# A change to a kernel

A Trainium2 kernel in Tile. Each change is traced through the code before it is run; then its result is given, and at the end why.

## The inputs

From the reference program:

~~~python
D_MODEL = 2048
BATCH = 1
SEQ = 256
DEPTH = 1
SGU_WIDTH = D_MODEL // 2
SGU_CHUNK = 128
SGU_GROUPS = 8
SGU_GROUP_DIM = SGU_WIDTH // SGU_GROUPS
HY_WIDTH = D_MODEL // 2
HY_ORDER = 2
HY_SHORT = 3
HY_EMB = 33
HY_BANDS = (HY_EMB - 1) // 2
HY_FILTER_HIDDEN = 64
HY_DIRS = 2
HY_DECAY_TARGET = 1e-2
HY_FAST_DECAY = 0.3
HY_SLOW_DECAY = 1.5
HY_FILTER_INIT_SCALE = 0.05
N_BRANCHES = 2
D_FF = 4 * D_MODEL
IN_WIDTH = 2 * SGU_WIDTH + (HY_ORDER + 1) * HY_WIDTH + N_BRANCHES * D_MODEL
N_MOD = 6
DEEPNORM_ALPHA = (2.0 * DEPTH) ** 0.25
DEEPNORM_BETA = (8.0 * DEPTH) ** -0.25
LN_EPS = 1e-5
DEPTH_2 = 2
N_MIXERS = 4
WIDTH = D_MODEL
EPS = 1e-6
CONV_WIDTH = 31
HG_HEAD_DIM = 128
HG_HEADS = WIDTH // HG_HEAD_DIM
HG_CHUNK = 64
DA_HEAD_DIM = 128
DA_HEADS = WIDTH // (2 * DA_HEAD_DIM)
DA_V_DIM = 2 * DA_HEAD_DIM
ROPE_THETA = 500000.0
ROPE_DIM = DA_HEAD_DIM // 4
Q_BLOCK = 128
FN_GROUPS = 8
FN_GROUP_DIM = WIDTH // FN_GROUPS
N_CONV = len(range(0, DEPTH_2, N_MIXERS))
def setup_inputs(seed=0):
    out = dict(first_inputs(seed))
    for name, value in second_inputs(seed + 1).items():
        if name != "x":
            out[name + "_2"] = value
    return out
def setup_inputs(seed=0):
    import zlib
    import numpy as np
    out = dict(_drawn_inputs(seed))
    spreads = {}
    factors = {'b_ada': 5.045,
     'b_in': 8.0,
     'sgu_ln_g': 8.0,
     'sgu_ln_b': 41.454,
     'sgu_b': 8.0,
     'hy_conv_b': 8.0,
     'hy_w1': 5.436,
     'hy_b1': 8.0,
     'hy_w2': 4.649,
     'hy_b2': 8.0,
     'hy_freq': 8.0,
     'hy_w3': 4.556,
     'b_o': 5.813,
     'b_m1': 8.0,
     'b_m2': 5.63,
     'conv_norm_2': 3.957,
     'conv_dw_b_2': 2.985,
     'conv_ln_g_2': 5.181,
     'conv_ln_b_2': 5.761,
     'hgrn_o_norm_2': 46.968,
     'hgrn_norm_2': 3.548,
     'hgrn_lb_fwd_2': 3.014,
     'hgrn_lb_bwd_2': 3.115}
    for name, (base, spread) in spreads.items():
        noise = np.random.default_rng([zlib.crc32(name.encode()), seed]).standard_normal(out[name].shape)
        drawn = base * np.exp(spread * noise) if base else spread * noise
        out[name] = __import__('jax').numpy.asarray(drawn.astype(out[name].dtype))
    for name, factor in factors.items():
        out[name] = (out[name] * factor).astype(out[name].dtype)
    return out
~~~

## The kernel

This version passes the check below. Parts that the changes do not touch are left out, as marked.

~~~python
import math
from collections import deque
import numpy as np
import concourse.bacc as bacc
import concourse.bass as bass
import concourse.tile as tile
from concourse import mybir
from concourse.bass_utils import run_bass_kernel_spmd
F32 = mybir.dt.float32
F32R = mybir.dt.float32r
I32 = mybir.dt.int32
U8 = mybir.dt.uint8
AF = mybir.ActivationFunctionType
OP = mybir.AluOpType
AX = mybir.AxisListType
PSUM = bass.MemoryType.PSUM
D = 2048
T = 256
KT = 16
ALPHA = float(2.0 ** 0.25)
TWO_PI = 2.0 * math.pi
C1 = 6.28125
C2 = float(np.float32(np.floor((TWO_PI - C1) * 2 ** 21) / 2 ** 21))
# ... lines 24 to 30 stand in the diff
    ("hgrn_norm", 16), ("lbf0", 16), ("lbf1", 16), ("lbb0", 16), ("lbb1", 16),
    ("o_norm", 1),
]
# ... lines 34 to 42 left out
ZH = [[16 + half * 4 + p * 8 + i for p in (2, 0, 1) for i in range(4)] for half in range(2)]
def spread(main, late, skip=0):
    out = main[:skip]
    main = main[skip:]
# ... lines 47 to 53 left out
def conv_order():
    out = []
    z = 0
    for j in range(16):
        out += [j, 16 + j]
        if ZFIRST <= j and z < 16 - ZTAIL:
            out.append(32 + z)
            z += 1
# ... lines 62 to 69 stand in the diff
        main.append(("w_br", j))
        if j + LEAD < 16:
            main += [("w_in", 40 + j + LEAD), ("w_in", 56 + j + LEAD)]
    main += [("w_o", j) for j in range(14)]
    plan += spread(main, ada[2] + ada[4] + ada[3], 2) + [("w_o", 14), ("w_o", 15)]
    main = []
    for c in range(4):
        main += [("w_m1", c * 16 + j) for j in range(16)]
        if c == 0:
            main = spread(main, ada[5], 2)
# ... lines 80 to 88 left out
class Kernel:
    def __init__(self, nc, tc, A, out):
        self.nc, self.tc, self.A, self.out = nc, tc, A, out
        self.side = deque()
        self.serial = deque()
        self.pre = []
    def col(self, name, j=0, n=1):
        o = OFF[name] + j
        return self.par[:, o:o + n]
    def start_stream(self):
        self.plan = make_plan()
        self.pos = 0
        self.mains = 0
        self.todo = deque(p for p in self.plan if p[0] != "w_ada")
        self.todo_ada = deque(p for p in self.plan if p[0] == "w_ada")
# ... lines 104 to 130 stand in the diff
        nc = self.nc
        src = w[:, half * 8:half * 8 + 8, :]
        t = self.hp.tile([128, 2, 8, 128], F32R, name="wh", tag="wh")
        nc.scalar.activation(t[:, 0], src, AF.Copy)
        nc.vector.tensor_tensor(t[:, 1], src, t[:, 0].bitcast(F32), op=OP.subtract)
        self.prepped.append((name, i, half, t))
# ... lines 137 to 141 left out
    def top_up(self, n):
        while self.mains < n and self.ready:
            self.prep()
    def take(self, name, i, half=0):
# ... lines 146 to 155 left out
    def add(self, gen):
        self.side.append(gen)
        return gen
# ... lines 159 to 174 left out
    def drain(self, gen):
        while gen in self.side:
# ... lines 177 to 183 left out
    def a8(self, pool=None):
        return (pool or self.ap).tile([128, 2048], F32, name="a8", tag="a8")
    def acts(self, n=2, pool=None):
        ts = [self.a8(pool).rearrange("p (k t) -> p k t", t=T) for _ in range(n)]
        return [ts[k // 8][:, k % 8, :] for k in range(8 * n)]
    def acts_r(self, n=2, pool=None):
        ts = [(pool or self.ap).tile([128, 8, T], F32R, name="a8", tag="a8", bufs=NA if pool is None else 2) for _ in range(n)]
        return [t[:, k, :] for t in ts for k in range(8)]
    def split_acts(self, n=2, pool=None):
        return list(zip(self.acts_r(n, pool), self.acts_r(n, pool)))
    def split(self, src, pair, eng=None, first=None):
# ... lines 195 to 200 left out
        (eng or nc.vector).tensor_tensor(lo, src, hi.bitcast(F32), op=OP.subtract)
    def mmt(self):
        return self.pm.tile([128, 512], F32, name="mm", tag="mm")
    def aux(self):
        return self.px.tile([128, 512], F32, name="aux", tag="aux")
    def tmp(self, n=256):
        return (self.tp if n == 256 else self.pa).tile([128, n], F32, name=f"t{n}", tag=f"t{n}", bufs=4)
    def mmk(self, out, w, k, act, start, stop):
        xh, xl = act
        mm = self.nc.tensor.matmul
# ... lines 211 to 213 left out
    def mm8(self, out, w, acts, start=True, stop=True):
        for k in range(8):
            self.mmk(out, w, k, acts[k], start and k == 0, stop and k == 7)
    def slots(self, keys, acts, evac, group=2, hold=0):
        keys = list(keys)
        g = min(group, len(keys))
        if g > 1:
            first = []
            while len(first) < g:
                self.adas()
                key = keys[len(first)]
                first.append((self.mmt(), [self.take(*key, h) for h in range(2)]))
            for k in range(16):
                for ps, w in first:
                    self.mmk(ps[:, :T], w[k // 8], k % 8, acts[k], k == 0, k == 15)
            self.top_up(NWH)
            held = [ps[:, :T] for ps, w in first]
            for i in range(g, g + hold):
                held.append(self.one(keys[i], acts))
            g += hold
            for i, ps in enumerate(held):
                evac(i, ps)
                if not hold:
                    self.tick()
        else:
# ... lines 239 to 247 stand in the diff
        self.adas()
        for half, out, acts in ((0, out0, acts0), (1, out1, acts1)):
            w = self.take(*key, half)
            for f in self.pre:
                f()
            self.pre = []
            self.top_up(NWH - 1)
# ... lines 255 to 291 stand in the diff
        nc = self.nc
        n = st["n"]
        st["n"] += 1
        sq = self.tmp()
        nc.scalar.activation(sq, y, AF.Square)
        new = ((y, sq) if st["mean"] else (sq,))
        if n == 0:
            st["first"] = new
        elif n < 15:
            if n == 1:
                st["acc"] = [self.tp.tile([128, 256], F32, name=f"sa{st['which']}{i}",
                                          tag=f"sa{st['which']}{i}", bufs=1) for i in range(len(new))]
            for i, a in enumerate(new):
                nc.gpsimd.tensor_tensor(st["acc"][i], st["acc"][i] if n > 1 else st["first"][i], a,
                                        op=OP.add)
# ... lines 307 to 314 left out
    def stats_sum(self, st, src, o):
# ... lines 316 to 319 left out
        for i, a in enumerate(src):
            for b in range(2):
                c = 4 * i + 2 * b + o
                self.nc.tensor.matmul(st["st"][:, c:c + 1], a[:, b * 128:b * 128 + 128],
                                      self.ones[:, 0:1], start=True, stop=True)
    def stat_fin(self, st, eps):
        nc = self.nc
# ... lines 327 to 335 stand in the diff
        if mean:
            nc.vector.tensor_tensor(v[:, 8:10], v[:, 4:6], v[:, 4:6], op=OP.mult)
            nc.vector.tensor_tensor(v[:, 10:12], v[:, 6:8], v[:, 8:10], op=OP.subtract)
            nc.vector.tensor_scalar(v[:, 12:14], v[:, 10:12], 0.0, eps, op0=OP.max, op1=OP.add)
        else:
            nc.vector.tensor_scalar(v[:, 12:14], v[:, 4:6], eps, None, op0=OP.add)
        nc.gpsimd.tensor_tensor(r[:, 0:2], v[:, 12:14], self.mhalf[:, 0:2], op=OP.pow)
        if mean:
            nc.vector.tensor_tensor(r[:, 2:4], v[:, 4:6], r[:, 0:2], op=OP.mult)
        dg = self.tp.tile([128, 4, 128], F32, name="dg", tag="dg", bufs=1)
        for i in range(n):
            nc.vector.tensor_scalar(dg[:, i, :], self.ident, r[:, i:i + 1], None, op0=OP.mult)
        bc = self.aux()
        for i in range(n):
            nc.tensor.matmul(bc[:, i * 128:i * 128 + 128], self.ones, dg[:, i, :], start=True,
                             stop=True)
        return bc
    def run(self):
        nc, tc, A = self.nc, self.tc, self.A
        import contextlib
        with contextlib.ExitStack() as es:
            cp = es.enter_context(tc.tile_pool(name="consts", bufs=1))
            self.wp = es.enter_context(tc.tile_pool(name="wp", bufs=NW))
            self.hp = es.enter_context(tc.tile_pool(name="hp", bufs=NWH))
            self.dp = es.enter_context(tc.tile_pool(name="dp", bufs=1, space=bass.MemoryType.DRAM))
            self.ap = es.enter_context(tc.tile_pool(name="ap", bufs=NA))
            self.tp = es.enter_context(tc.tile_pool(name="tp", bufs=4))
            self.pa = self.tp
            self.pm = es.enter_context(tc.tile_pool(name="pm", bufs=4, space=PSUM))
            self.px = es.enter_context(tc.tile_pool(name="px", bufs=3, space=PSUM))
# ... lines 366 to 386 stand in the diff
                self.phase_a2()
# ... lines 388 to 434 stand in the diff
    def lower_bounds(self):
        nc = self.nc
        L = self.lb
        o = OFF["lbf0"]
        assert OFF["lbf1"] == o + 16 and OFF["lbb0"] == o + 32 and OFF["lbb1"] == o + 48
        tab = self.par[:, o:o + 64].rearrange("p (d r j) -> p d r j", d=2, r=2)
        t0, t1 = tab[:, :, 0, :], tab[:, :, 1, :]
        def v(i):
            return L[:, i, :].rearrange("p (d j) -> p d j", d=2)
        tt = nc.vector.tensor_tensor
        tt(v(0), t0, t1, op=OP.max)
        tt(v(1), t0, v(0), op=OP.subtract)
        tt(v(2), t1, v(0), op=OP.subtract)
        nc.scalar.activation(v(1), v(1), AF.Exp)
        nc.scalar.activation(v(2), v(2), AF.Exp)
        tt(v(3), v(1), v(2), op=OP.add)
        nc.vector.reciprocal(v(4), v(3))
        tt(v(1), v(1), v(4), op=OP.mult)
        tt(v(2), v(2), v(4), op=OP.mult)
        tt(v(3), v(1), v(2), op=OP.add)
        tt(v(6), v(3), v(1), op=OP.subtract)
        nc.vector.tensor_scalar(v(7), v(6), -1.0, 1.0, op0=OP.mult, op1=OP.add)
# ... lines 457 to 545 stand in the diff
        nc.sync.dma_start(wt, self.A["sgwt"].rearrange("p (g q) -> p g q", g=8))
        s = self.A["sgu_b"]
        nc.sync.dma_start(b2, bass.AP(tensor=s.tensor, offset=s.offset, ap=[[0, 128], [128, 8], [1, 128]]))
        self.sgwt, self.sgb2 = wt, b2
        yield
        yield
        for g4 in range(2):
            ps = self.aux()
            nc.tensor.matmul(ps, self.ones, wt[:, g4 * 4:g4 * 4 + 4, :].rearrange("p g q -> p (g q)"),
                             start=True, stop=True)
            for g in range(g4 * 4, g4 * 4 + 4):
                nc.vector.scalar_tensor_tensor(
                    b2[:, g, :], ps[:, (g % 4) * 128:(g % 4) * 128 + 128],
                    self.col("sgu_ln_b", g), b2[:, g, :], op0=OP.mult, op1=OP.add)
            yield
    def phase_a1(self):
        nc, tc = self.nc, self.tc
# ... lines 563 to 569 stand in the diff
            nc.gpsimd.memset(z[:, 0:1], 0.0)
# ... lines 571 to 584 stand in the diff
                return
            def g():
                yield
                pt = self.aux()
                for b in range(2):
                    nc.tensor.transpose(pt[:, b * 128:b * 128 + 128], dst[:, b * 128:b * 128 + 128],
                                        self.ident)
                i = j % 4
                nc.scalar.activation(vx[:, part, :, i * 128:(i + 1) * 128],
                                     pt[:, :T].rearrange("p (b c) -> p b c", b=2), AF.Copy)
            self.add(g())
# ... lines 596 to 604 stand in the diff
            K = load_k(0)
            yield
            yield
            for n in range(2):
                Y = []
                kk, kd0 = K
                for f in range(2):
                    ur, us = self.aux(), self.aux()
# ... lines 613 to 617 left out
                    kd = kd0 if f == 0 else kr
                    y = self.pa.tile([128, 2, 512], F32, name="yy", tag="yy", bufs=2)
# ... lines 620 to 629 left out
                if n == 0:
                    K = load_k(1)
                yield
                if n == 0:
                    for b in range(2):
                        ps = self.aux()
                        s = slice(b * 128, b * 128 + 128)
                        q = 0
                        for f in range(2):
                            for r in range(2):
                                nc.tensor.matmul(ps, self.dft[:, 4 + 2 * r + f, s], Y[f][:, r, :],
                                                 start=q == 0, stop=q == 3)
                                q += 1
                        tt(vt[:, b, :], ps, xt[:, b, :], op=OP.mult)
# ... lines 644 to 649 stand in the diff
                        q = 0
                        for f in range(2):
                            for r in range(2):
                                nc.tensor.matmul(ps[:, :T], Y[f][:, r, s], self.dft[:, 4 + 2 * r + f, :],
                                                 start=q == 0, stop=q == 3)
                                q += 1
                        j = half * 4 + i
                        t = self.tmp()
# ... lines 658 to 671 stand in the diff
            t = self.tmp()
            nc.scalar.activation(t, ps, AF.Gelu, bias=self.col("b_in", 8 + j))
            def g():
                yield
                pt = self.aux()
                for b in range(2):
                    nc.tensor.transpose(pt[:, b * 128:b * 128 + 128], t[:, b * 128:b * 128 + 128],
                                        self.ident)
# ... lines 680 to 696 left out
        self.drain(hy0)
        self.drain(hy1)
# ... lines 699 to 720 left out
        def gates(j):
            gts[j] = self.tmp(512).rearrange("p (a t) -> p a t", a=2)
            for a in range(2):
                ps = self.one(("w_in", 40 + a * 16 + j), h)
                nc.scalar.activation(gts[j][:, a, :], ps, AF.Sigmoid,
                                     bias=self.col("b_in", 40 + a * 16 + j))
# ... lines 727 to 730 left out
        for j in range(16):
            pb = self.mmt()
# ... lines 733 to 747 left out
    def phase_a2(self):
        nc = self.nc
        tt, stt, ts = nc.vector.tensor_tensor, nc.vector.scalar_tensor_tensor, nc.vector.tensor_scalar
        ma = self.ma
        x = self.load_x()
        b1 = self.der[:, 0, :]
# ... lines 754 to 776 left out
    def phase_ff(self):
        nc = self.nc
        tt, stt, ts = nc.vector.tensor_tensor, nc.vector.scalar_tensor_tensor, nc.vector.tensor_scalar
# ... lines 780 to 820 left out
    def phase_conv(self):
        nc = self.nc
        tt, stt, ts = nc.vector.tensor_tensor, nc.vector.scalar_tensor_tensor, nc.vector.tensor_scalar
# ... lines 824 to 848 left out
        zt = [t[:, k, :] for t in [self.pc.tile([128, 8, T], F32, name=f"zt{i}") for i in range(2)] for k in range(8)]
        st2 = self.stats_start(1)
        at = {}
# ... lines 852 to 854 left out
        def ev(i, ps):
            m = order[i]
            part, j = divmod(m, 16)
            rstd = rs()
            if part == 0:
                at[j] = self.pc.tile([128, 256], F32, name="at", tag="at", bufs=2)
# ... lines 861 to 876 left out
        def dw(j):
            v = vp[j % NVP]
            dwc = lambda k: dww[:, k * 16 + j:k * 16 + j + 1]
            acc = cv[j]
# ... lines 881 to 916 left out
        def fin():
            parts = [self.acts_r(1), self.acts_r(1, self.pc)]
            ca.extend(zip(parts[0] + parts[1], self.acts_r(1, self.pc) + self.acts_r(1)))
            yield
            bc = self.stat_fin(st2, 1e-6)
            for k in self.norm_apply(cv, bc):
                nc.scalar.activation(cv[k], cv[k], AF.Silu, bias=cb[:, k:k + 1], scale=cg[:, k:k + 1])
                product(k)
                if k % 2:
                    yield
# ... lines 927 to 938 left out
        self.slots([("conv_out", j) for j in range(16)], ca, evo)
# ... lines 940 to 942 left out
    def rms_late(self, st):
        nc = self.nc
        box = []
# ... lines 946 to 952 stand in the diff
        return get
    def phase_hgrn(self):
        nc = self.nc
        tt, stt, ts = nc.vector.tensor_tensor, nc.vector.scalar_tensor_tensor, nc.vector.tensor_scalar
        gt, gts = nc.gpsimd.tensor_tensor, nc.gpsimd.tensor_scalar
        act = nc.scalar.activation
        x, h, rs = self.x, self.h, self.rs
        mi = self.ap.tile([128, 7, 128], I32, name="a8", tag="a8")
# ... lines 961 to 967 stand in the diff
        def ev(i, ps):
            j, part = divmod(i, 4)
            rstd = rs()
            t = tl([128, 256], f"g{part}", 1 if part else 2)
            tt(t, ps, rstd, op=OP.mult)
# ... lines 973 to 975 left out
        def head(j, u):
            q, af, ab, iv = u
            L, M = self.lb[:, 6, :], self.lb[:, 7, :]
            K = tl([128, 2, 256], "K")
# ... lines 980 to 995 left out
            kd = self.tmp()
# ... lines 997 to 1000 left out
            def gather(m):
                a = K[:]
                src = bass.AP(tensor=a.tensor, offset=a.offset,
# ... lines 1004 to 1085 left out
        self.slots(keys, h, ev, hold=1)
# ... lines 1087 to 1093 left out
        self.slots([("hgrn_in", 64 + j) for j in range(16)], h, evz, group=1)
        self.flush()
        def evo(j, ps):
            t = self.tmp()
            tt(t, ps, x[j], op=OP.add)
            nc.sync.dma_start(self.out[j], t)
        self.slots([("hgrn_out", j) for j in range(16)], oa, evo)
# ... lines 1101 to 1108 stand in the diff
ZTAIL = 6
def slots_of(w):
    K, N = w.shape
    q = K // 2048
    return np.ascontiguousarray(w.reshape(q, 16, 128, N // 128, 128).transpose(3, 0, 2, 1, 4)
                                ).reshape(N // 128 * q, 128, 2048)
def shape_constants():
# ... lines 1116 to 1119 left out
    S = np.sin(ang)
# ... lines 1121 to 1132 left out
    dft = np.stack(rows, 1).astype(np.float32).reshape(128, 9 * 256)
# ... lines 1134 to 1137 left out
    arg = (bands * om).astype(np.float32).astype(np.float64)
    feats = np.concatenate([tl, np.cos(arg), -np.sin(arg)], axis=-1).astype(np.float32)
    lo, hi = math.log(1e-2) / 1.5, math.log(1e-2) / 0.3
    deltas = np.abs(np.linspace(lo, hi, 1024, dtype=np.float32))
    win = np.exp((-tl * deltas).astype(np.float32).astype(np.float64)).astype(np.float32)
    win = np.ascontiguousarray(win.reshape(2, 128, 1024).transpose(1, 0, 2)).reshape(128, 2048)
    i = np.arange(128)
    masks = []
    for lv in range(7):
        m = 1 << lv
        mk = ((i[:, None] // (2 * m)) == (i[None, :] // (2 * m))) & ((i[:, None] // m) != (i[None, :] // m))
        masks.append(mk)
    masks = np.stack(masks, 1).astype(np.int32).reshape(128, 7 * 128)
    return dft, feats, win, masks
def kernel(**I):
# ... lines 1153 to 1161 stand in the diff
    a["w_o"] = slots_of(I["w_o"][0])
    a["w_m1"] = slots_of(I["w_m1"][0])
    a["w_m2"] = slots_of(I["w_m2"][0])
    a["conv_in"] = slots_of(I["conv_w_in_2"][0])
    a["conv_out"] = slots_of(I["conv_w_out_2"][0])
# ... lines 1167 to 1173 stand in the diff
        "ln2_g": I["ln2_g"][0], "ln2_b": I["ln2_b"][0], "conv_norm": I["conv_norm_2"][0],
        "conv_dw_b": I["conv_dw_b_2"][0], "conv_ln_g": I["conv_ln_g_2"][0],
        "conv_ln_b": I["conv_ln_b_2"][0], "hgrn_norm": I["hgrn_norm_2"][0],
        "lbf0": I["hgrn_lb_fwd_2"][0], "lbf1": I["hgrn_lb_fwd_2"][1],
        "lbb0": I["hgrn_lb_bwd_2"][0], "lbb1": I["hgrn_lb_bwd_2"][1],
        "o_norm": I["hgrn_o_norm_2"][0],
    }
    a["conv_dw"] = np.ascontiguousarray(I["conv_dw_2"][0].reshape(496, 128).T)
    a["par"] = np.ascontiguousarray(
        np.concatenate([src[n].reshape(w, 128).T for n, w in VECS], axis=1))
# ... lines 1184 to 1198 stand in the diff
    a["xt"] = np.ascontiguousarray(I["x"][0].T.reshape(16, 128, 256).transpose(1, 0, 2)).reshape(128, 4096)
    nc = bacc.Bacc("TRN2", target_bir_lowering=False, num_devices=1)
    A = {}
    for k, v in a.items():
        A[k] = nc.dram_tensor(k, list(v.shape), mybir.dt.from_np(v.dtype), kind="ExternalInput").ap()
# ... lines 1204 to 1211 left out
~~~

## The check

Each version is built for the chip and then run in the instruction-level simulator with its race detector on. The run must end, and the outputs must be finite and agree with the reference within bounds. A version can fail by a data race, a semaphore race, a deadlock, NaN or inf, wrong values, a read of memory that it has not written, or a refusal by the build. The simulator fills memory that was never written with NaN and refuses most reads of bytes that still belong to an earlier tile. Tile gives a tile its slot at its first write; tiles of one tag take their slots in the order in which the code first writes them, while other ready work may be reordered; a deadlock over slots is found when the kernel is built. The race detector takes semaphore waits and drains, with what follows from them, as order. Queue order serves between TensorE's matmuls and transposes, except in the row-tile case below; on another engine it does not order a compute instruction's write after an earlier compute instruction's read, whatever the distance. It also counts as data races, when nothing orders them, two engines on one PSUM bank and 32-partition quadrant, reads included; two matmuls from different row tiles of one tiling mode into one bank and quadrant; and two Pool instructions in which different Q7 cores both read or both write the same 16 partitions, the cores being counted from each operand's start partition. A wait on an engine's compute instruction covers its earlier compute instructions. Most reads of SBUF or PSUM bytes last written under another tensor's name are refused, padding included.

## Change 1, to the kernel above

~~~diff
--- before.py
+++ after.py
@@ -24,7 +24,7 @@
 C3 = float(np.float32(TWO_PI - C1 - C2))
 MAGIC = 12582912.0
 VECS = [
-    ("c", 16), ("b_ada", 96), ("b_in", 72), ("sgu_ln_g", 8), ("sgu_ln_b", 8),
+    ("b_ada", 96), ("b_in", 72), ("sgu_ln_g", 8), ("sgu_ln_b", 8),
     ("hyw0", 24), ("hyw1", 24), ("hyw2", 24), ("hy_conv_b", 24), ("b_o", 16),
     ("ln1_g", 16), ("ln1_b", 16), ("b_m1", 64), ("b_m2", 16), ("ln2_g", 16), ("ln2_b", 16),
     ("conv_norm", 16), ("conv_dw_b", 16), ("conv_ln_g", 16), ("conv_ln_b", 16),
@@ -62,8 +62,8 @@
     return out + [32 + i for i in range(z, 16)]
 def make_plan():
     ada = [[("w_ada", v * 16 + k) for k in range(16)] for v in range(6)]
-    plan = ada[1] + ada[0]
-    main = [("w_in", m) for m in ZH[0] + ZH[1] + list(range(8, 16)) + list(range(0, 8))]
+    plan = []
+    main = [("w_in", m) for m in ZH[1] + list(range(8, 16)) + list(range(0, 8))]
     for j in range(LEAD):
         main += [("w_in", 40 + j), ("w_in", 56 + j)]
     for j in range(16):
@@ -104,27 +104,39 @@
         self.ready = deque()
         self.ready_ada = deque()
         self.prepped = deque()
-        self.start = 32
-        for _ in range(NADA):
-            self.fetch_ada(self.gp)
-        for _ in range(NW):
-            self.fetch_ada(self.wp)
+        self.first = deque()
+        for k in range(16):
+            self.first.extend([("w_ada", 16 + k), ("w_ada", k), ("w_s", k)])
+        self.arrived = deque()
+        for pool in (self.wp, self.gp):
+            for _ in range(NADA if pool is self.gp else NW):
+                self.fetch_first(pool)
     def load(self, pool, tag, name, i):
         t = pool.tile([128, KT, 128], F32, name=tag, tag=tag)
-        self.nc.sync.dma_start(t, self.A[name][i].rearrange("p (k m) -> p k m", m=128))
+        n = self.A[name].shape[-1] // 128
+        self.nc.sync.dma_start(t[:, :n], self.A[name][i].rearrange("p (k m) -> p k m", m=128))
         return t
     def fetch(self):
         if self.todo:
             name, i = self.todo.popleft()
             self.ready.append([name, i, self.load(self.wp, "w", name, i), 0])
-    def fetch_ada(self, pool):
-        if pool is self.wp and self.start == 0:
+    def fetch_ada(self):
+        if self.todo_ada:
+            name, i = self.todo_ada.popleft()
+            self.ready_ada.append(self.load(self.gp, "wa", name, i))
+    def fetch_first(self, pool):
+        if self.first:
+            name, i = self.first.popleft()
+            self.arrived.append((name, i, self.load(pool, "w" if pool is self.wp else "wa", name, i),
+                                 pool))
+        elif pool is self.wp:
             self.fetch()
-        elif self.todo_ada:
-            self.start = max(self.start - 1, 0)
-            name, i = self.todo_ada.popleft()
-            t = self.load(pool, "w" if pool is self.wp else "wa", name, i)
-            self.ready_ada.append((t, pool))
+        else:
+            self.fetch_ada()
+    def take_first(self, name, i):
+        a, b, t, pool = self.arrived.popleft()
+        assert (a, b) == (name, i)
+        return t, pool
     def prep(self):
         e = self.ready[0]
         name, i, w, half = e
@@ -239,9 +251,10 @@
             g = 0
         for i in range(g, len(keys)):
             evac(i, self.one(keys[i], acts))
-    def one(self, key, acts):
+    def one(self, key, acts, ps=None):
         self.adas()
-        ps = self.mmt()
+        if ps is None:
+            ps = self.mmt()
         self.pair(key, ps[:, :T], acts[:8], ps[:, :T], acts[8:], joined=True)
         return ps[:, :T]
     def pair(self, key, out0, acts0, out1, acts1, joined=False, start=True, stop=True):
@@ -255,37 +268,18 @@
             self.mm8(out, w, acts, start=start and (half == 0 or not joined),
                      stop=stop and (half == 1 or not joined))
             self.tick()
+    def dot(self, w, v, k):
+        w = w.rearrange("p k m -> p (k m)")
+        self.nc.vector.scalar_tensor_tensor(w, w, 1.0, self.cond, op0=OP.mult, op1=OP.mult,
+                                            accum_out=self.dots[:, v, k:k + 1])
     def ada(self):
         v, k = divmod(self.plan[self.pos][1], 16)
         self.pos += 1
-        w, pool = self.ready_ada.popleft()
-        w = w.rearrange("p k m -> p (k m)")
-        nc = self.nc
-        if k == 0:
-            self.acc = self.a8()
-            nc.vector.tensor_scalar(self.acc, w, self.cond[:, 0:1], None, op0=OP.mult)
-        else:
-            nc.vector.scalar_tensor_tensor(self.acc, w, self.cond[:, k:k + 1], self.acc,
-                                           op0=OP.mult, op1=OP.add)
-        self.fetch_ada(pool)
+        self.dot(self.ready_ada.popleft(), v, k)
+        self.fetch_ada()
         if k == 15:
-            acc = self.acc
-            def fin():
-                for j0 in (0, 8):
-                    ps = self.aux()
-                    for j in range(8):
-                        c = (j0 + j) * 128
-                        nc.tensor.matmul(ps[:, j:j + 1], acc[:, c:c + 128], self.ones[:, 0:1],
-                                         start=True, stop=True)
-                    m = self.mod[:, v, j0:j0 + 8]
-                    nc.vector.tensor_tensor(m, ps[:, :8], self.col("b_ada", v * 16 + j0, 8), op=OP.add)
-                    if v in (1, 4):
-                        nc.vector.tensor_scalar(m, m, 1.0, None, op0=OP.add)
-                    yield
-            if v == 0:
-                self.ada_fin = fin()
-            else:
-                self.add(fin()) if v > 1 else list(fin())
+            self.nc.vector.tensor_tensor(self.mod[:, v, :], self.dots[:, v, :], self.bada[:, v, :],
+                                         op=OP.add)
     def stats_start(self, which, mean=True):
         return {"n": 0, "mean": mean, "which": which, "st": self.st0[:, which * 8:which * 8 + 8]}
     def stats_add(self, st, y):
@@ -327,9 +321,9 @@
         self.stats_sum(st, st["acc"], 0)
         self.stats_sum(st, st["last"], 1)
         mean = st["mean"]
-        v = self.tp.tile([128, 16], F32, name="sv", tag="sv")
+        v = self.tp.tile([128, 16], F32, name="sv", tag="sv", bufs=2)
         n = 4 if mean else 2
-        r = self.tp.tile([128, 4], F32, name="sr", tag="sr")
+        r = self.tp.tile([128, 4], F32, name="sr", tag="sr", bufs=2)
         nc.vector.tensor_reduce(v[:, 0:n], st["st"][:, 0:2 * n].rearrange("p (a j) -> p a j", j=2),
                                 op=OP.add, axis=AX.X)
         nc.vector.tensor_scalar(v[:, 4:4 + n], v[:, 0:n], 1.0 / D, None, op0=OP.mult)
@@ -366,21 +360,18 @@
             es.enter_context(tc.manual_schedule())
             self.st0 = self.px.tile([128, 512], F32, name="st", tag="st", bufs=1)
             self.par = cp.tile([128, NPAR], F32, name="par")
-            nc.scalar.dma_start(self.par, A["par"])
             self.ident = cp.tile([128, 128], F32, name="ident")
-            nc.scalar.dma_start(self.ident, A["ident"])
             self.ones = cp.tile([128, 128], F32, name="ones")
             nc.vector.memset(self.ones, 1.0)
             self.mhalf = cp.tile([128, 2], F32, name="mhalf")
             nc.vector.memset(self.mhalf, -0.5)
             self.mod = cp.tile([128, 6, 16], F32, name="mod")
             self.der = cp.tile([128, 12, 16], F32, name="der")
-            self.cond = cp.tile([128, 16], F32, name="cond")
-            nc.scalar.activation(self.cond, self.col("c", 0, 16), AF.Silu)
+            self.dots = cp.tile([128, 6, 16], F32, name="dots")
+            self.bada = self.col("b_ada", 0, 96).rearrange("p (v k) -> p v k", v=6)
             self.lb = cp.tile([128, 8, 32], F32, name="lb")
-            self.lower_bounds()
             with tc.tile_pool(name="gp", bufs=NADA) as self.gp:
-                self.start_stream()
+                self.cond = self.gp.tile([128, 2048], F32, name="cond", tag="cond", bufs=1)
                 with tc.tile_pool(name="pa", bufs=1) as self.pa:
                     self.phase_0()
                     self.phase_a1()
@@ -388,47 +379,81 @@
                 self.phase_ff()
             self.top_up(NWH)
             with tc.tile_pool(name="pc", bufs=1) as self.pc:
+                self.rp = self.pc
                 self.phase_conv()
             with tc.tile_pool(name="ph", bufs=2) as self.ph:
+                self.rp = self.ph
                 self.phase_hgrn()
             assert self.pos == len(self.plan)
     def phase_0(self):
-        nc = self.nc
+        nc, A = self.nc, self.A
+        s = A["c"]
+        nc.sync.dma_start(self.cond, bass.AP(tensor=s.tensor, offset=s.offset, ap=[[0, 128], [1, 2048]]))
+        nc.scalar.dma_start(self.par, A["par"])
+        self.start_stream()
         filt = self.filters()
         next(filt)
-        x = None
-        live = True
-        for n in range(32):
-            for _ in range(2 if n % 4 == 3 else 1):
-                if live:
-                    got = next(filt, "end")
-                    if got == "x":
-                        x = self.load_x()
-                    elif got == "end":
-                        live = False
-            self.ada()
+        nc.scalar.activation(self.cond, self.cond, AF.Silu)
+        x = self.acts()
+        self.load_half(x, 0)
+        zb = self.col("hy_conv_b", 0, 24)
+        zt = self.tmp()[:, 0:24]
+        nc.gpsimd.tensor_tensor(zt, self.col("b_in", 16, 24), self.col("hyw1", 0, 24), op=OP.mult)
+        nc.gpsimd.tensor_tensor(zb, zb, zt, op=OP.add)
+        for v in (1, 4):
+            nc.gpsimd.tensor_scalar(self.bada[:, v, :], self.bada[:, v, :], 1.0, None, op0=OP.add)
+        h = self.split_acts()
+        for _ in range(PRE):
+            next(filt)
+        acc = [self.mmt() for _ in range(4)] + [self.aux(), self.st0]
+        acc = [a[:, o:o + T] for a in acc for o in (0, T)]
+        def prepare(k):
+            for v in (1, 0):
+                w, pool = self.take_first("w_ada", v * 16 + k)
+                self.dot(w, v, k)
+                self.fetch_first(pool)
+            w, pool = self.take_first("w_s", k)
+            ws = [self.hp.tile([128, 2, 8, 128], F32R, name="wh", tag="wh") for _ in range(2)]
+            for i in range(2):
+                nc.scalar.activation(ws[i][:, 0, :6], w[:, i * 6:i * 6 + 6, :], AF.Copy)
+                (nc.gpsimd if i else nc.vector).tensor_tensor(
+                    ws[i][:, 1, :6], w[:, i * 6:i * 6 + 6, :], ws[i][:, 0, :6].bitcast(F32),
+                    op=OP.subtract)
+            nc.vector.tensor_tensor(self.mod[:, 0:2, k], self.dots[:, 0:2, k], self.bada[:, 0:2, k],
+                                    op=OP.add)
+            m1, m0 = self.mod[:, 1, k:k + 1], self.mod[:, 0, k:k + 1]
+            t = self.tmp()
+            nc.vector.tensor_scalar(t, x[k], m1, m0, op0=OP.mult, op1=OP.add)
+            nc.scalar.activation(h[k][0], x[k], AF.Identity, bias=m0, scale=m1)
+            nc.vector.tensor_tensor(h[k][1], t, h[k][0].bitcast(F32), op=OP.subtract)
+            self.fetch_first(pool)
+            return ws
+        mm = nc.tensor.matmul
+        ws = prepare(0)
+        for k in range(16):
+            nxt = prepare(k + 1) if k < 15 else None
+            if k == 3:
+                self.load_half(x, 8)
+                nc.scalar.dma_start(self.ident, A["ident"])
+            for i in range(12):
+                if i % 4 == 0:
+                    next(filt, None)
+                wt = ws[i // 6]
+                mm(acc[i], wt[:, 0, i % 6, :], h[k][0], start=k == 0 and i % 2 == 0, stop=False)
+                mm(acc[i], wt[:, 0, i % 6, :], h[k][1], start=False, stop=False)
+                mm(acc[i], wt[:, 1, i % 6, :], h[k][0], start=False, stop=k == 15)
+            ws = nxt
         for _ in filt:
             pass
-        h = self.split_acts()
-        self.top_up(2)
-        lag = deque()
-        for k in range(16):
-            if k in (0, 8):
-                next(self.ada_fin)
-            t = self.tmp()
-            m1, m0 = self.mod[:, 1, k:k + 1], self.mod[:, 0, k:k + 1]
-            nc.vector.tensor_scalar(t, x[k], m1, m0, op0=OP.mult, op1=OP.add)
-            nc.scalar.activation(h[k][0], x[k], AF.Identity, bias=m0, scale=m1)
-            lag.append((t, k))
-            while lag and (len(lag) > 2 or k == 15):
-                t, q = lag.popleft()
-                nc.vector.tensor_tensor(h[q][1], t, h[q][0].bitcast(F32), op=OP.subtract)
         self.h = h
+        self.z0 = acc
     def load_x(self):
         x = self.acts()
         for k in (0, 8):
-            self.nc.scalar.dma_start(self._pair(x, k), self.A["xt"][:, k * 256:k * 256 + 2048])
+            self.load_half(x, k)
         return x
+    def load_half(self, x, k):
+        self.nc.scalar.dma_start(self._pair(x, k), self.A["xt"][:, k * 256:k * 256 + 2048])
     def _pair(self, acts, k):
         a = acts[k]
         return bass.AP(tensor=a.tensor, offset=a.offset, ap=[a.ap[0], [1, 2048]])
@@ -457,89 +482,85 @@
     def filters(self):
         nc, A = self.nc, self.A
         tt = nc.vector.tensor_tensor
-        self.dft = self.pa.tile([128, 9, 256], F32, name="dft")
-        nc.scalar.dma_start(self.dft, A["dft"].rearrange("p (r c) -> p r c", r=9))
-        fe = self.a8()[:64, :1024]
-        nc.scalar.dma_start(fe[:, 0:387], A["hyp"])
-        w3 = [self.a8() for _ in range(2)]
-        nc.scalar.dma_start(w3[0][:64, :], A["hy_w3"][:, 0:2048])
-        nc.scalar.dma_start(w3[1][:64, :], A["hy_w3"][:, 2048:4096])
+        fe = self.pa.tile([128, 8, 128], F32, name="yy", tag="yy", bufs=2).rearrange("p a b -> p (a b)")
+        nc.scalar.dma_start(fe[:, 0:451], A["hyp"])
+        w3 = self.a8()
+        nc.scalar.dma_start(w3, A["hy_w3"])
         win = self.a8().rearrange("p (b c) -> p b c", b=2)
         nc.scalar.dma_start(win, A["win"].rearrange("p (b c) -> p b c", b=2))
-        skip = self.a8()[0:1, :]
-        nc.scalar.dma_start(skip, A["hy_skip"])
-        feats, w1, w2 = fe[:33, 0:256], fe[:33, 256:320], fe[:, 320:384]
-        b1, b2, fr = fe[:, 384:385], fe[:, 385:386], fe[:, 386:387]
+        skips = [self.tp.tile([128, 256], F32, name=f"sa{i}{j}", tag=f"sa{i}{j}", bufs=1)[0:1, :]
+                 for i in range(2) for j in range(2)]
+        skips += [t for d in [self.tp.tile([128, 4, 128], F32, name="dg", tag="dg", bufs=1), self.tmp(512)]
+                  for t in ([d[0:1, 0:2, :].rearrange("p a b -> p (a b)"), d[0:1, 2:4, :].rearrange("p a b -> p (a b)")]
+                            if len(d.shape) == 3 else [d[0:1, 0:T], d[0:1, T:512]])]
+        for i, t in enumerate(skips):
+            nc.scalar.dma_start(t, A["hy_skip"][:, i * T:i * T + T])
+        self.dft = self.pa.tile([128, 9, 256], F32, name="dft")
         yield
-        hid = None
-        for lhs, rhs, b in ((w1, feats, b1), (w2, None, b2)):
+        hid = fe[:33, 0:256]
+        for lhs, P, o in ((fe[:33, 256:320], 64, 0), (fe[:64, 320:448], 128, 1)):
             ps = self.aux()
-            nc.tensor.matmul(ps[:64, :T], lhs, feats if rhs is not None else hid, start=True,
-                             stop=True)
-            a = self.tmp(512)[:64, :]
+            nc.tensor.matmul(ps[:P, :T], lhs, hid, start=True, stop=True)
+            a = self.tmp(512)[:P, :]
             arg, kk = a[:, 0:256], a[:, 256:512]
-            nc.vector.tensor_scalar(arg, ps[:64, :T], b, fr, op0=OP.add, op1=OP.mult)
-            yield
+            nc.vector.tensor_scalar(arg, ps[:P, :T], fe[:P, 448 + o:449 + o], fe[:P, 450:451],
+                                    op0=OP.add, op1=OP.mult)
             nc.vector.tensor_scalar(kk, arg, 1.0 / TWO_PI, None, op0=OP.mult)
             nc.vector.tensor_scalar(kk, kk, MAGIC, None, op0=OP.add)
             nc.vector.tensor_scalar(kk, kk, MAGIC, None, op0=OP.subtract)
+            yield
             for c in (C1, C2, C3):
                 nc.vector.scalar_tensor_tensor(arg, kk, -c, arg, op0=OP.mult, op1=OP.add)
             nc.vector.tensor_scalar(arg, arg, -3.1415925, 3.1415925, op0=OP.max, op1=OP.min)
-            hid = fe[:, 512:768] if rhs is not None else fe[:, 768:1024]
+            hid = fe[:P, 451 + o * 256:707 + o * 256]
             nc.scalar.activation(hid, arg, AF.Sin)
+            if o == 0:
+                nc.scalar.dma_start(self.dft, A["dft"].rearrange("p (r c) -> p r c", r=9))
             yield
-        hs = [self.a8().rearrange("p (b c) -> p b c", b=2) for _ in range(2)]
-        hd = [self.a8().rearrange("p (b c) -> p b c", b=2) for _ in range(2)]
-        def gen(n, half, b):
-            c = slice(half * 512, half * 512 + 512)
-            lt = hid[:, b * 128:(b + 1) * 128]
-            pf, pb = self.aux(), self.mmt()
+        self.K = {}
+        self.kspec = self.dp.tile([2, 128, 2560], F32, name="kspec")
+        for half, n in ((1, 0), (1, 1), (0, 0), (0, 1)):
+            hsd = self.a8().rearrange("p (d b c) -> p d b c", d=2, b=2)
             o = n * 1024 + half * 512
-            nc.tensor.matmul(pf, lt, w3[0][:64, o:o + 512], start=True, stop=True)
-            nc.tensor.matmul(pb, lt, w3[1][:64, o:o + 512], start=True, stop=True)
-            yield
-            f1, f2 = self.tmp(512), self.tmp(512)
-            tt(f1, pf, win[:, b, c], op=OP.mult)
-            tt(f2, pb, win[:, b, c], op=OP.mult)
-            nc.gpsimd.tensor_tensor(hs[n][:, b, c], f1, f2, op=OP.add)
-            nc.gpsimd.tensor_tensor(hd[n][:, b, c], f1, f2, op=OP.subtract)
-        prev = None
-        for n in range(2):
-            for half in range(2):
+            for b in range(2):
+                s = slice(b * 128, b * 128 + 128)
+                for q in range(2):
+                    ps = self.aux()
+                    for d in range(2):
+                        r = slice(d * 64, d * 64 + 64)
+                        nc.tensor.matmul(ps[:, d * T:d * T + T], hid[r, s],
+                                         w3[r, o + q * T:o + q * T + T], start=True, stop=True)
+                    f = self.tmp(512)
+                    c = half * 512 + q * T
+                    tt(f.rearrange("p (d c) -> p d c", d=2), ps.rearrange("p (d c) -> p d c", d=2),
+                       win[:, b, None, c:c + T].to_broadcast([128, 2, T]), op=OP.mult)
+                    for d in range(2):
+                        c = slice(q * T, q * T + T)
+                        nc.gpsimd.tensor_tensor(hsd[:, d, b, c], f[:, 0:T], f[:, T:512],
+                                                op=OP.subtract if d else OP.add)
+                        if b == 0 and d == 0:
+                            tt(hsd[0:1, 0, 0, c], hsd[0:1, 0, 0, c], skips[o // T + q], op=OP.add)
+                    yield
+            kk = self.a8().rearrange("p (r f c) -> p r f c", r=2, f=2)
+            kd = self.pa.tile([128, 512], F32, name="kd", tag="kd", bufs=2)
+            for which in range(5):
+                ps = self.aux()
                 for b in range(2):
-                    g = gen(n, half, b)
-                    next(g)
-                    if prev:
-                        list(prev)
-                    prev = g
+                    r, f = divmod(which, 2)
+                    lt = (self.dft[:, 8, b * 128:b * 128 + 128] if which == 4 else
+                          self.dft[:, 2 * r + b, f * 128:f * 128 + 128])
+                    nc.tensor.matmul(ps, lt, hsd[:, which in (2, 3), b], start=b == 0, stop=b == 1)
+                nc.scalar.activation(kd if which == 4 else kk[:, r, f, :], ps, AF.Copy)
+                if which < 4:
                     yield
-        list(prev)
-        yield
-        for n in range(2):
-            tt(hs[n][0:1, 0, :], hs[n][0:1, 0, :], skip[:, n * 1024:(n + 1) * 1024], op=OP.add)
-        yield "x"
-        self.kspec = self.dp.tile([4, 128, 2560], F32, name="kspec")
-        for n in range(2):
-            for half in range(2):
-                c = slice(half * 512, half * 512 + 512)
-                kk = self.a8().rearrange("p (r f c) -> p r f c", r=2, f=2)
-                kd = self.tmp(512)
-                for which in range(5):
-                    ps = self.aux()
-                    src = hs[n] if which in (0, 1, 4) else hd[n]
-                    for b in range(2):
-                        r, f = divmod(which, 2)
-                        lt = (self.dft[:, 8, b * 128:b * 128 + 128] if which == 4 else
-                              self.dft[:, 2 * r + b, f * 128:f * 128 + 128])
-                        nc.tensor.matmul(ps, lt, src[:, b, c], start=b == 0, stop=b == 1)
-                    dst = kd if which == 4 else kk[:, r, f, :]
-                    nc.scalar.activation(dst, ps, AF.Copy)
-                    yield
-                nc.vector.memset(kk[0:1, 1, 0, :], 0.0)
-                d = self.kspec[half * 2 + n]
+            nc.gpsimd.memset(kk[0:1, 1, 0, :], 0.0)
+            if half:
+                d = self.kspec[n]
                 nc.scalar.dma_start(d[:, 0:2048].rearrange("p (r f c) -> p r f c", r=2, f=2), kk)
                 nc.scalar.dma_start(d[:, 2048:2560], kd)
+            else:
+                self.K[n] = kk, kd
+            yield
     def sgu_bias(self):
         nc = self.nc
         wt, b2 = [self.pa.tile([128, 8, 128], F32, name="yy", tag="yy", bufs=2) for _ in range(2)]
@@ -563,7 +584,7 @@
         tt, stt, ts = nc.vector.tensor_tensor, nc.vector.scalar_tensor_tensor, nc.vector.tensor_scalar
         h = self.h
         x2 = self.a8().rearrange("p (g t) -> p g t", t=T)
-        yb = self.split_acts(1)
+        yb = []
         zb = []
         for i in range(2):
             z = self.pa.tile([128, 258], F32, name=f"zb{i}")
@@ -571,14 +592,16 @@
             nc.gpsimd.memset(z[:, 257:258], 0.0)
             zb.append(z)
         cnt = [0]
-        def ev_h(m, vx, ps):
+        def ev_h(m, vx, ps, zz=None):
             part, j = divmod(m, 8)
-            z = zb[cnt[0] % 2]
-            cnt[0] += 1
+            z = zz
+            if z is None:
+                z = zb[cnt[0] % 2]
+                cnt[0] += 1
             nc.scalar.activation(z[:, 1:257], ps, AF.Identity, bias=self.col("b_in", 16 + m))
             dst = x2[:, j, :] if part == 2 else self.tmp()
-            ts(dst, z[:, 1:257], self.col("hyw1", m), self.col("hy_conv_b", m), op0=OP.mult,
-               op1=OP.add)
+            nc.scalar.activation(dst, ps, AF.Identity, bias=self.col("hy_conv_b", m),
+                                 scale=self.col("hyw1", m))
             stt(dst, z[:, 0:256], self.col("hyw0", m), dst, op0=OP.mult, op1=OP.add)
             stt(dst, z[:, 2:258], self.col("hyw2", m), dst, op0=OP.mult, op1=OP.add)
             if part == 2:
@@ -596,9 +619,11 @@
         def hyena(half, vx):
             vt, xt = vx[:, 0], vx[:, 1]
             def load_k(n):
+                if half == 0:
+                    return self.K.pop(n)
                 kk = self.a8().rearrange("p (r f c) -> p r f c", r=2, f=2)
-                kd = self.pa.tile([128, 512], F32, name="kd", tag="kd", bufs=1)
-                d = self.kspec[half * 2 + n]
+                kd = self.pa.tile([128, 512], F32, name="kd", tag="kd", bufs=2)
+                d = self.kspec[n]
                 nc.sync.dma_start(kk, d[:, 0:2048].rearrange("p (r f c) -> p r f c", r=2, f=2))
                 nc.sync.dma_start(kd, d[:, 2048:2560])
                 return kk, kd
@@ -644,6 +669,8 @@
                         yield
                     yield
                 else:
+                    if half == 0:
+                        yb.extend(self.split_acts(1))
                     for i in range(4):
                         ps = self.aux()
                         s = slice(i * 128, i * 128 + 128)
@@ -658,14 +685,30 @@
                         tt(t, ps[:, :T], x2[:, j, :], op=OP.mult)
                         self.split(t, yb[j], nc.gpsimd)
                         yield
-        def z_hyena(half):
-            vx = self.a8().rearrange("p (a b c) -> p a b c", a=2, b=2)
-            ms = ZH[half]
-            self.slots([("w_in", m) for m in ms], h, lambda i, ps: ev_h(ms[i] - 16, vx, ps),
-                       group=1 if half else 2)
-            return self.add(hyena(half, vx))
-        hy0 = z_hyena(0)
-        hy1 = z_hyena(1)
+        def vx_tile():
+            return self.a8().rearrange("p (a b c) -> p a b c", a=2, b=2)
+        vx = vx_tile()
+        zz = self.a8()[:, :7 * 258].rearrange("p (i t) -> p i t", t=258)
+        nc.gpsimd.memset(zz[:, :, 0:1], 0.0)
+        nc.gpsimd.memset(zz[:, :, 257:258], 0.0)
+        def ev0():
+            for i, ps in enumerate(self.z0):
+                ev_h(ZH[0][i] - 16, vx, ps, zz[:, i, :] if i < 7 else None)
+                if i % 2:
+                    yield
+        e0 = self.add(ev0())
+        hy0 = None
+        vx1 = None
+        self.top_up(NWH - 1)
+        self.lower_bounds()
+        for i, m in enumerate(ZH[1]):
+            ps = self.one(("w_in", m), h, self.aux() if i < 2 else None)
+            if hy0 is None and e0 not in self.side:
+                hy0 = self.add(hyena(0, vx))
+            if vx1 is None:
+                vx1 = vx_tile()
+            ev_h(m - 16, vx1, ps)
+        hy1 = self.add(hyena(1, vx1))
         vn = self.a8().rearrange("p (b c) -> p b c", b=2)
         bst = self.pa.tile([128, 2, 8, 6], F32, name="bst")
         def ev_v(j, ps):
@@ -946,7 +989,7 @@
         def get():
             if not box:
                 bc = self.stat_fin(st, 1e-6)
-                r = self.tp.tile([128, 256], F32, name="rstd", tag="rstd", bufs=1)
+                r = self.rp.tile([128, 256], F32, name="rstd", tag="rstd", bufs=1)
                 nc.scalar.activation(r, bc[:, :T], AF.Copy)
                 box.append(r)
             return box[0]
@@ -961,7 +1004,8 @@
         nc.scalar.dma_start(mi, self.A["masks"].rearrange("p (l c) -> p l c", l=7))
         msk = self.ph.tile([128, 7, 128], U8, name="msk", tag="msk", bufs=1)
         nc.vector.tensor_copy(msk, mi)
-        o = self.acts()
+        o = [t[:, k, :] for t in [self.ph.tile([128, 8, T], F32, name=f"o{i}", tag=f"o{i}", bufs=1)
+                                  for i in range(2)] for k in range(8)]
         cur = {}
         def tl(shape, tag, bufs=2):
             return self.ph.tile(shape, F32, name=tag, tag=tag, bufs=bufs)
@@ -1101,8 +1145,9 @@
 NW = 3
 NWH = 4
 NADA = 2
-NA = 11
+NA = 10
 NPOOL = 14
+PRE = 5
 NVP = 5
 NSTEP = 6
 ZFIRST = 0
@@ -1153,9 +1198,10 @@
     I = {k: np.asarray(v) for k, v in I.items()}
     f = np.float32
     a = {}
-    a["w_ada"] = np.ascontiguousarray(I["w_ada"][0].reshape(16, 128, 6, 2048).transpose(2, 0, 1, 3)
-                                      ).reshape(96, 128, 2048)
+    a["w_ada"] = np.ascontiguousarray(I["w_ada"][0].T).reshape(96, 128, 2048)
     a["w_in"] = slots_of(I["w_in"][0])
+    a["w_s"] = np.ascontiguousarray(I["w_in"][0].reshape(16, 128, 72, 128)[:, :, ZH[0]]
+                                    ).reshape(16, 128, 1536)
     wa = I["w_branch_a"][0].reshape(8, 128, 16, 128)
     wb = I["w_branch_b"][0].reshape(8, 128, 16, 128)
     a["w_br"] = np.ascontiguousarray(np.concatenate([wa, wb], 0).transpose(2, 1, 0, 3)).reshape(16, 128, 2048)
@@ -1167,7 +1213,7 @@
     a["hgrn_in"] = slots_of(I["hgrn_w_in_2"][0])
     a["hgrn_out"] = slots_of(I["hgrn_w_out_2"][0])
     src = {
-        "c": I["c"][0], "b_ada": I["b_ada"][0], "b_in": I["b_in"][0], "sgu_ln_g": I["sgu_ln_g"][0],
+        "b_ada": I["b_ada"][0], "b_in": I["b_in"][0], "sgu_ln_g": I["sgu_ln_g"][0],
         "sgu_ln_b": I["sgu_ln_b"][0], "hyw0": I["hy_conv_w"][0, 0], "hyw1": I["hy_conv_w"][0, 1],
         "hyw2": I["hy_conv_w"][0, 2], "hy_conv_b": I["hy_conv_b"][0], "b_o": I["b_o"][0],
         "ln1_g": I["ln1_g"][0], "ln1_b": I["ln1_b"][0], "b_m1": I["b_m1"][0], "b_m2": I["b_m2"][0],
@@ -1184,15 +1230,17 @@
     a["ident"] = np.eye(128, dtype=f)
     dft, feats, win, masks = shape_constants()
     a["dft"], a["win"], a["masks"] = dft, win, masks
-    hyp = np.zeros((64, 387), f)
+    hyp = np.zeros((128, 451), f)
     hyp[:33, 0:256] = feats.T
     hyp[:33, 256:320] = I["hy_w1"][0]
-    hyp[:, 320:384] = I["hy_w2"][0]
-    hyp[:, 384] = I["hy_b1"][0]
-    hyp[:, 385] = I["hy_b2"][0]
-    hyp[:, 386] = I["hy_freq"][0]
+    for o in (0, 64):
+        hyp[:64, 320 + o:384 + o] = I["hy_w2"][0]
+        hyp[o:o + 64, 448] = I["hy_b1"][0]
+        hyp[o:o + 64, 449] = I["hy_b2"][0]
+        hyp[o:o + 64, 450] = I["hy_freq"][0]
     a["hyp"] = hyp
-    a["hy_w3"] = np.ascontiguousarray(I["hy_w3"][0])
+    a["hy_w3"] = np.concatenate([I["hy_w3"][0][:, :2048], I["hy_w3"][0][:, 2048:]], axis=0)
+    a["c"] = I["c"]
     a["hy_skip"] = np.ascontiguousarray(I["hy_skip"][0].reshape(1, 2048))
     a["sgwt"] = np.ascontiguousarray(I["sgu_w"][0].transpose(2, 0, 1)).reshape(128, 1024)
     a["sgu_b"] = np.ascontiguousarray(I["sgu_b"][0].reshape(1, 1024))
~~~

### Trace

1. Hunks in diff order.
- `VECS`: "c" leaves `par`; offsets shift by 16.
- `make_plan`: `ada[1] + ada[0]` and `ZH[0]` leave the plan.
- `start_stream`, `load`, `fetch_*`: a `first` queue of 48 loads through tags "w" (3 slots) and "wa" (2); `load` writes `t[:, :n]`.
- `one`: optional `ps`.
- `dot`, `ada`: in-place VectorE product with `accum_out` into `dots`.
- `stat_fin`: "sv", "sr" get 2 slots.
- `run`: `dots`, `bada`, `cond` [128, 2048] in `gp`; the `par`, `ident` and `lower_bounds` instructions move.
- `phase_0`: bias folding on GpSimd; twelve accumulators in four "mm" banks, one "aux" bank and `st0`.
- `filters`: `fe` in "yy", stacked `w3`, eight `skips`, paired matmuls into one "aux" tile, `K` kept in SBUF for half 0.
- `phase_a1`: `yb` deferred, `ev_h` on ScalarE, `zz`, `ev0`, "kd" with 2 slots.
- `rms_late`, `phase_hgrn`: `rstd` and `o` move to phase pools.
- Constants `NA = 10`, `PRE = 5`; host layouts of `w_ada`, `w_s`, `hyp`, `hy_w3`, `c`.

2. Load stream. The first five fetches are (w_ada,16), (w_ada,0), (w_s,0) into "w" and (w_ada,17), (w_ada,1) into "wa". Each `take_first` is followed by one `fetch_first` into the same pool, and both queues are FIFO, so `prepare(k)` meets 16+k, k, (w_s,k) in order for k = 0 to 15. For `w_s`, n = 1536/128 = 12. The reads are `w[:, 0:6]` and `w[:, 6:12]`, inside the loaded part. Each refill is traced after its slot's readers.

3. `dot`. Host `w_ada.T` reshaped to (96,128,2048) puts output column (v·16+k)·128+p on partition p. `cond` is `c` broadcast with partition step 0, then Silu in place, traced before `prepare(0)`. The row sum lands in `dots[:, v, k]`, which matches the `b_ada` column layout. `mod[:, 0:2, k]` reads two `dots` entries written just above. The +1 for v in (1, 4) is added once into `bada`, before any read. The values agree with the removed code.

4. Accumulators. `acc[2j]` is columns 0:256 and `acc[2j+1]` columns 256:512 of one bank. Can one group's start clear the other's bits? The flag is `start=k == 0 and i % 2 == 0`. At k=0, i=0 clears bank bits and writes 0:256; i=1 finds clear bits on 256:512 and overwrites, then adds. For k=1 to 14 both add. This is the single-start idiom that the Trainium skill, "PSUM — Partial Sum Buffer", gives for groups on disjoint columns. With `st0` in its own tag, the bank count is pm 4, aux 3, st 1, which is 8. One aux slot is held, leaving two for `filters`.

5. `x` loading. `load_half(x, 0)` fills x[0..7]. At k=3, `prepare(4)` runs and then `load_half(x, 8)`. `prepare(8)` is traced at k=7, after that load. `ident` is loaded at k=3; its printed readers are the transposes in `ev_h` and `ev_v`, and `stat_fin`, all later.

6. Filter front. `fe[:, 0:451]` is loaded on 128 partitions. Layer one writes `fe[:64, 451:707]`. Layer two takes `fe[:64, 320:448]`, w2 duplicated, with P=128 and writes `hid = fe[:128, 707:963]`, below 1024. Bias columns 448, 449 and 450 are filled for both halves on the host. Each read byte has a writer under the name "yy".

7. Paired matmuls. The lines are:
`ps = self.aux()`, `for d in range(2): r = slice(d * 64, d * 64 + 64)`, `nc.tensor.matmul(ps[:, d * T:d * T + T], hid[r, s], w3[r, o + q * T:o + q * T + T], start=True, stop=True)`.
First trip: half=1, n=0, o=512, b=0, q=0.
- d=0: `hid[0:64, 0:128]` and `w3[0:64, 512:768]`, output `ps[:, 0:256]`, partitions 0 to 127.
- d=1: `hid[64:128, 0:128]` and `w3[64:128, 512:768]`, output `ps[:, 256:512]`, partitions 0 to 127.
`ps` is [128, 512] fp32, 2048 bytes per partition, one bank. The Trainium skill, "TensorE: Matmul & The Clock Gate", states that the row tile position follows the start partition of `lhsT` and `rhs`, and that matmuls in distinct row groups run concurrently. So d=0 is row tile 0 and d=1 is row tile 64, both with K=64, M=128, one tiling mode.

8. Does anything order the two? They are adjacent on the TensorE queue, with no `yield` and no other instruction between them. The second reads `hid` and `w3`, which the first does not write, and their output columns are disjoint. Tile gives two TensorE instructions queue order only, and no manual dependency is printed. The check states that queue order does not serve across row tiles, and counts two matmuls from different row tiles of one mode into one bank and quadrant as a race. The PSUM page cited in step 4 reports the same pairing as a collision on the chip. All four quadrants are shared. The removed `gen` put its two products in `pf` and `pb`, two banks, both operands at partition 0. The pair races on every trip, 16 in all.

9. When is it met? The first `next(filt)` stops after the loads. `PRE = 5` calls follow: four finish the two layers, and the fifth runs the half=1, n=0, b=0, q=0 trip. This is traced before `prepare(0)` and before any accumulator matmul.

10. Skips. Index `o // T + q` for o=512 gives 2, 3; for o=1536 gives 6, 7; for o=0 gives 0, 1; for o=1024 gives 4, 5. The `self.tmp(512)` holding skips 6, 7 is the first of four "t512" slots. It is read in the second group, (1,1), while `a`, `a` and the `f` tiles are released after their readers, so a free slot exists at each first write. GpSimd adds on `hsd` use operands that all start at partition 0.

11. Yields. The filter has 1 + 4 + 4×9 = 41 yields; the calls number 1 + 5 + 48, so it ends inside the loop and `self.K` holds both entries.

12. "a8" slots against NA = 10. In `phase_0`: `w3`, `win`, x (2), h (4) make 8; `hsd` and `kk` make 10. For (0,1), at about k=9, K[0] is held, and x's first tile is free after `prepare(7)`; `hsd` takes it, and `kk` needs one more: 7 + K0 + `hsd` + `kk` = 10. It fits exactly. The count in `phase_a1` depends on ticks in lines left out, and the SBUF total cannot be formed without them.

13. `ev_h`. `dst = hyw1·ps + (conv_b + b_in·hyw1)` equals the old `hyw1·(ps + b_in) + conv_b`, since `zb` is folded once in `phase_0`. `zz` spans 7×258 = 1806 columns; edges 0 and 257 are memset, the middle is written by the activation. Both PSUM reads are ScalarE.

14. `one(..., self.aux())` for i < 2 accumulates while `ev0` still holds `acc[8]`, `acc[9]` in an aux bank. Whether this closes depends on the tick order, which is left out.

15. Weighing. Steps 2, 3, 5, 6, 10, 11 and 13 close. A build refusal for space or a slot deadlock (steps 12, 14) would come earlier but is only possible, and the printed count fits. The row-tile pair of steps 7 and 8 is certain on every schedule and is reached early. The forecast is a data race on the "aux" bank in `filters`.

Verdict before the run: it fails with a data race (chance of passing: 6 in 100).

### Result

The version failed with a data race.

~~~text
PsumBankConflict: PSUM bank conflict (core 0): PE WRITE(aux_171) and the earlier PE WRITE(aux_171) both use PSUM bank 6, partitions 0-31, and nothing orders them: the earlier instruction is PE instruction #3 and engine PE is only synchronized with PE instructions through #2. PSUM collision: two Tensor Engine matmuls from different row tiles (stationary operands at SBUF partitions 0 and 64, tiling mode 64x128) write the same PSUM bank quadrant (partitions 0-127 and 0-127) without ordering. The PE array runs different row tiles of one tiling mode concurrently; on trn2 this is NRT error 1004 (PSUM_COLLISION) at 4 or more fp32 columns per matmul and silently wrong sums at 1-2 columns.
Prior Instruction I-172 :  PE Matmult wait:S[Activation_49]>=3 out=[dt.float32@aux_171_set:[[512, 128], [1, 256]]] in=[dt.float32@a8_112_set+512:[[2048, 64], [1, 256]], dt.float32@yy_110_set+707:[[1024, 64], [1, 128]]] start_tensor_calc=True stop_tensor_calc=True tile_size=(64, 128) tile_position=(0, 0) 
Current Instruction I-173 :  PE Matmult out=[dt.float32@aux_171_set+256:[[512, 128], [1, 256]]] in=[dt.float32@a8_112_set+131584:[[2048, 64], [1, 256]], dt.float32@yy_110_set+66243:[[1024, 64], [1, 128]]] start_tensor_calc=True stop_tensor_calc=True tile_size=(64, 128) tile_position=(64, 0)  update:S[PE_49]+=2
~~~

## Why change 1 failed

Another version passed the same check. Against the failing version (the hunks that bear on the fault; 3 others are left out):

~~~diff
--- before.py
+++ after.py
@@ -512,8 +512,15 @@
             for c in (C1, C2, C3):
                 nc.vector.scalar_tensor_tensor(arg, kk, -c, arg, op0=OP.mult, op1=OP.add)
             nc.vector.tensor_scalar(arg, arg, -3.1415925, 3.1415925, op0=OP.max, op1=OP.min)
-            hid = fe[:P, 451 + o * 256:707 + o * 256]
-            nc.scalar.activation(hid, arg, AF.Sin)
+            if o == 0:
+                hid = self.tmp()[:64, :]
+                nc.scalar.activation(hid, arg, AF.Sin)
+            else:
+                hid = fe[:, 451:963].rearrange("p (d c) -> p d c", d=2)
+                nc.gpsimd.memset(hid, 0.0)
+                for r in range(2):
+                    nc.scalar.activation(hid[r * 64:r * 64 + 64, r, :], arg[r * 64:r * 64 + 64, :],
+                                         AF.Sin)
             if o == 0:
                 nc.scalar.dma_start(self.dft, A["dft"].rearrange("p (r c) -> p r c", r=9))
             yield
@@ -527,9 +534,8 @@
                 for q in range(2):
                     ps = self.aux()
                     for d in range(2):
-                        r = slice(d * 64, d * 64 + 64)
-                        nc.tensor.matmul(ps[:, d * T:d * T + T], hid[r, s],
-                                         w3[r, o + q * T:o + q * T + T], start=True, stop=True)
+                        nc.tensor.matmul(ps[:, d * T:d * T + T], hid[:, d, s],
+                                         w3[:, o + q * T:o + q * T + T], start=True, stop=True)
                     f = self.tmp(512)
                     c = half * 512 + q * T
                     tt(f.rearrange("p (d c) -> p d c", d=2), ps.rearrange("p (d c) -> p d c", d=2),
~~~

The fault is the pair of matmuls in `filters` under `for d in range(2)`, with `r = slice(d * 64, d * 64 + 64)`. For d=0, `hid[r, s]` and `w3[r, ...]` start at partition 0; for d=1 they start at 64. The message confirms it: I-172 has `tile_position=(0, 0)`, I-173 has `(64, 0)`, both `tile_size=(64, 128)`. Both write `aux_171`, columns 0:256 and 256:512 of bank 6, on partitions 0 to 127. I-173 waits on nothing, so only queue order separates them. The offsets name the first trip: `w3` at +512 and 64·2048+512 = 131584, `hid` at +707 and 64·1024+707 = 66243.

The rule, stated in the message and in the Trainium skill, "PSUM — Partial Sum Buffer": different row tiles of one tiling mode may not write one bank and quadrant unordered. The passing kernel's `gen` was protected twice: `pf` and `pb` were two banks, and both operands started at partition 0.

The repair cures it. `hid` becomes [128, 2, 256], zeroed by `nc.gpsimd.memset(hid, 0.0)`, and Sin fills only `hid[r * 64:r * 64 + 64, r, :]`. The matmuls on `hid[:, d, s]` and `w3[:, ...]` then span 128 rows from partition 0, one row tile; the zero rows cancel the other half of `w3`.

A chip would be harmed: that page reports error 1004 at four or more columns, and these write 256.

The trace in hindsight. Steps 7 and 8 decided it; the message matches step 7's first trip and step 9's timing, since I-172 is PE instruction #3.

Step 11 holds: "1 + 4 + 4×9 = 41 yields". Each group yields four times in the `q` loops, four times for `which < 4` and once at the end, 9; that count stands on recount, as do 16 trips and 1806 columns. 

The kernel was built, which settles the doubts of steps 12 and 14 on space and slot deadlock; both rested on left-out lines. The values claimed in steps 3, 4 and 13 were not run to an output in this version.

To carry over. When a change stacks two operands on partitions 0 and 64 and packs their matmul outputs into one PSUM tile, compare the start partitions of the operands for every pair of matmuls into that bank. For different row tiles of one tiling mode, use separate PSUM tiles, or full-height operands padded with zeros, or put a wait or an explicit drain between the two matmuls.
